# A change to a kernel

A Trainium2 kernel in raw Bass. Each change is traced through the code before it is run; then its result is given, and at the end why.

## The inputs

From the reference program:

~~~python
D_MODEL = 1024
BATCH = 1
SEQ = 1024
DEPTH = 1
DEC_BATCH = 1
DEC_SEQ = 32
PAST_LEN = 256
CHUNK = 64
HEAD_DIM = 64
A_HEADS = D_MODEL // (2 * HEAD_DIM)
A_KV_HEADS = max(1, A_HEADS // 4)
WINDOW = 128
A_PREV_CHUNKS = -(-WINDOW // CHUNK)
A_ROWS = A_PREV_CHUNKS * CHUNK
B_HEADS = D_MODEL // (2 * HEAD_DIM)
B_PREV_CHUNKS = 8
B_ROWS = B_PREV_CHUNKS * CHUNK
REL_CLIP = 128
ROT_DIM = HEAD_DIM // 4
ROPE_THETA = 500000.0
N_GROUPS = 4
EXPERTS_PER_GROUP = 8
TOP_K = 2
EXPERT_FF = D_MODEL // 4
RMS_EPS = 1e-6
MASK_VALUE = -1e30
A_Q = A_HEADS * HEAD_DIM
A_KV = A_KV_HEADS * HEAD_DIM
B_W = B_HEADS * HEAD_DIM
IN_SPLITS = (A_Q, A_Q + A_KV, A_Q + 2 * A_KV, A_Q + 2 * A_KV + B_W, A_Q + 2 * A_KV + 2 * B_W)
IN_WIDTH = A_Q + 2 * A_KV + 3 * B_W
MIX_WIDTH = A_Q + B_W
kernel_name = 'hymba_swa_sink_chunkband_hmoe_step'
~~~

The reference program's inputs, by name, type and shape:

~~~text
x_prompt: float32 [1, 1024, 1024]
x_sample: float32 [1, 32, 1024]
cache_a_k: float32 [1, 1, 128, 2, 64]
cache_a_v: float32 [1, 1, 128, 2, 64]
cache_b_k: float32 [1, 1, 256, 8, 64]
cache_b_v: float32 [1, 1, 256, 8, 64]
norm1: float32 [1, 1024]
w_in: float32 [1, 1024, 2304]
q_norm_a: float32 [1, 64]
k_norm_a: float32 [1, 64]
q_norm_b: float32 [1, 64]
k_norm_b: float32 [1, 64]
sinks_a: float32 [1, 8]
rel_bias_b: float32 [1, 8, 257]
out_norm_a: float32 [1, 512]
out_norm_b: float32 [1, 512]
w_out: float32 [1, 1024, 1024]
norm2: float32 [1, 1024]
w_router_group: float32 [1, 1024, 4]
b_router_group: float32 [1, 4]
w_router_expert: float32 [1, 4, 1024, 8]
b_router_expert: float32 [1, 4, 8]
w_gate: float32 [1, 4, 8, 1024, 256]
w_up: float32 [1, 4, 8, 1024, 256]
w_down: float32 [1, 4, 8, 256, 1024]
~~~

## The kernel

This version passes the check below. Parts that the changes do not touch are left out, as marked.

~~~python
import numpy as np
import concourse.bass as bass
from concourse import mybir
from contextlib import ExitStack
F32 = mybir.dt.float32
BF16 = mybir.dt.bfloat16
I32 = mybir.dt.int32
ALU = mybir.AluOpType
ACT = mybir.ActivationFunctionType
AXX = mybir.AxisListType.X
D = 1024
P = 128
KD = D // P
SEQ, DEC = 1024, 32
NT = SEQ // P + 1
ROWS = NT * P
HD = 64
HEADS = 8
CACHE_A, CACHE_B = 128, 256
EPS = 1e-6
NG, NE, FF = 4, 32, 256
NR = NG + NE
NBLOCK = 48
NINFO = NBLOCK + 3
KW = 5 * P
EW = 2 * KD * FF + 2 * D
W_PART = ((0, KD * FF), (KD * FF, 2 * KD * FF), (2 * KD * FF, EW))
FAR = 1 << 20
BIG = 1e30
CHUNK = (512, 256, 512, 512, 512)
Z_BANK = (0, 1, 2, 3, 1)
CHUNK_AT = (0, 4096, 6144, 10240, 14336)
class Chain:
    def __init__(self, eng, sem):
        self.eng, self.sem, self.base, self.k, self.i, self.per = eng, sem, 0, 0, None, 0
    def enter(self, i, per):
        self.i, self.per, self.k, self.base = i, per, 0, self.base + self.k
    def leave(self, times):
        assert self.k == self.per, (self.k, self.per)
        self.base, self.k, self.i = self.base + times * self.per, 0, None
    def link(self, ins):
        ins.then_inc(self.sem, 1)
        self.k += 1
        v = self.base + self.k
        v = v if self.i is None else self.i * self.per + v
        self.eng.wait_ge(self.sem, v)
def tile_keys(t):
    if t == NT - 1:
        return ([(ROWS, CACHE_A), (SEQ, DEC)], [(ROWS, CACHE_B), (SEQ, DEC)])
    a, b = max(0, t - 1), max(0, t - 4)
    return ([(a * P, (t + 1 - a) * P)], [(b * P, (t + 1 - b) * P)])
def build(nc, d, o):
    ctx = ExitStack()
    with ctx:
        def sem(name):
            return ctx.enter_context(nc.semaphore(name))
        arena = ctx.enter_context(nc.sbuf_tensor("arena", [P, 52700], F32))
        ps = ctx.enter_context(nc.psum_tensor("ps", [P, 8 * 512], F32))
        top = [0]
        def place(n, at=None):
            a = top[0] if at is None else at
            if at is None:
                top[0] += n
            assert a + n <= 52700, (a, n)
            return arena[:, a:a + n]
# ... lines 66 to 69 left out
        sinks = place(HEADS)
# ... lines 71 to 75 left out
        negm = place(2 * 16).rearrange("p (b c) -> p b c", b=2)
        mx = place(2)
        psum_e = place(2 * 16).rearrange("p (b c) -> p b c", b=2)
        esink = place(HEADS)
        rden = place(16)
# ... lines 81 to 87 left out
        qt = place(NT * D).rearrange("p (t g c) -> p t g c", t=NT, g=8)
        row = qt.rearrange("p t g c -> p t (g c)")
# ... lines 90 to 92 left out
        KC = ROWS + CACHE_B
        ktb = place(4 * KC).rearrange("p (g c) -> p g c", g=4)
        KCA = ROWS + CACHE_A
        kta = place(KCA)
# ... lines 97 to 129 left out
        def rt(n):
            return place(NT * n).rearrange("p (t c) -> p t c", t=NT)
        gmx, gsum, gp, idx, v1, v2, e12 = (rt(1) for _ in range(7))
        w12 = rt(2)
# ... lines 134 to 153 left out
        dtop = [free_from]
        def dplace(n):
            dtop[0] += n
            return place(n, dtop[0] - n)
        wx = [dplace(EW) for _ in range(4)][::-1]
        assert rtop <= free_from + 2 * EW
        xg = dplace(4 * D).rearrange("p (b c) -> p b c", b=4)
        xgt = dplace(2 * D).rearrange("p (b k c) -> p b k c", b=2, k=KD)
        yb = dplace(4 * D).rearrange("p (b c) -> p b c", b=4)
        sil = dplace(FF).rearrange("p (b c) -> p b c", b=2)
        hd = dplace(FF).rearrange("p (b c) -> p b c", b=2)
        hdt = dplace(FF).rearrange("p (b c) -> p b c", b=2)
        def bank(n, a=0, b=512):
            return ps[:, n * 512 + a:n * 512 + b]
        o_ps = bank(5)
        SCORES_AT = (0, 512)
        h2d = nc.dram_tensor("h2_rows", [ROWS, D], F32).ap()
        s_const = sem("constants_loaded")
        s_win = [sem(f"w_in{c}_loaded") for c in range(5)]
        s_xt = [sem(f"xt{j}_loaded") for j in range(2)]
        s_xr = [sem(f"xrow{j}_loaded") for j in range(2)]
        s_cache = sem("caches_loaded")
        s_mask = sem("masks_loaded")
        s_bload = sem("bias_loaded")
        s_cload = sem("stage_c_weights_loaded")
        s_xc = [sem(f"residual{j}_loaded") for j in range(2)]
        s_rload = sem("routing_constants_loaded")
        s_xg = sem("xt_scaled")
        s_eps = sem("eps_ready")
        s_ss26 = sem("head_squares_summed")
        s_rs26 = sem("head_rstd_ready")
        s_ssx = sem("x_squares_summed")
        s_rsx = sem("x_rstd_ready")
        s_z = sem("z_chunks_made")
        s_zev = sem("z_chunks_copied")
        s_zn = sem("z_normed")
        s_tr = sem("z_transposed")
        s_tea = sem("transposes_copied_by_act")
        s_tev = sem("transposes_copied_by_dve")
        s_qk = sem("scores_made")
        s_sp = sem("scores_biased")
        s_p = sem("probs_ready")
        s_pt = sem("probs_transposed")
        s_ptv = sem("probs_t_copied_by_dve")
        s_pta = sem("probs_t_copied_by_act")
        s_pv = sem("heads_summed")
        s_es = sem("sinks_exp")
        s_nsk = sem("sinks_shifted")
        s_on = sem("mixer_out_divided")
        s_so = sem("mixer_squares_summed")
        s_og = sem("mixer_out_normed")
        s_t1 = sem("mixer_out_transposed")
        s_ota = sem("ot_copied_by_act")
        s_otv = sem("ot_copied_by_dve")
        s_op = sem("out_projected")
# ... lines 209 to 231 left out
        s_x2o = sem("residual_stored")
        s_w = [[sem(f"expert{j}_{part}_loaded") for part in ("half0", "half1", "down")] for j in range(4)]
        s_g = [sem(f"rows_gathered{j}") for j in range(4)]
        s_gi = sem("indices_copied")
# ... lines 236 to 238 left out
        s_xv = sem("rows_t_copied_by_dve")
        s_gu = sem("gate_up_made")
        s_sil = sem("silu_ready")
        s_h = sem("hidden_ready")
        s_ht = sem("hidden_transposed")
        s_hta = sem("hidden_t_copied")
        s_y = sem("expert_out_made")
        s_ya = sem("expert_out_copied_by_act")
        s_yv = sem("expert_out_copied_by_dve")
        s_add = sem("expert_out_added")
        s_kv = sem("states_stored")
        s_dve = sem("dve_own")
        s_act = sem("act_own")
        s_pool = sem("pool_own")
        C_TR, C_H = 5, 3
        units = [(t, m, h) for t in range(NT) for h in range(HEADS) for m in (0, 1)]
        NU = len(units)
        def unit_info(u):
            t, m, h = units[u]
            segs = tile_keys(t)[m]
            tiles, c = [], 0
            for col, n in segs:
                for k in range(0, n, P):
                    tiles.append((c + k, (col + k) // P, min(P, n - k)))
                c += n
            return t, m, h, segs, tiles, c
        def stat_at(m, h):
            return h // 4 * 8 + m * 4 + h % 4
        def first_bias(t, m):
            if t == NT - 1:
                return 0 if m == 0 else 2 * P
            return ((1 - min(t, 1)) if m == 0 else (4 - min(t, 4))) * P
        def pieces(do, u):
            for t in (u // 16 - 2, u // 16 - 1):
                if 0 <= t < NT:
                    do(t, u - 16 * (t + 1))
        block = ctx.enter_context(nc.Block())
        @block.sync
        def _(sp_):
            def load_x(t, j):
                sp_.dma_start(xt[:, j], d["xT"][t]).then_inc(s_xt[j], 16)
                sp_.dma_start(xr[:, j], d["x"][t]).then_inc(s_xr[j], 16)
            load_x(0, 0)
# ... lines 282 to 299 left out
            sp_.wait_ge(s_zev, 5 + 5 * NT)
            sp_.dma_start(o["kb_p"], ktb[:, :, SEQ - 512:SEQ]).then_inc(s_kv, 16)
            sp_.dma_start(o["ka_p"], kta[:, SEQ - P:SEQ]).then_inc(s_kv, 16)
            sp_.dma_start(o["vb_p"], vb[:, 4:8, :]).then_inc(s_kv, 16)
            sp_.dma_start(o["va_p"], va[:, 7, :]).then_inc(s_kv, 16)
            sp_.dma_start(o["kb_s"], ktb[:, :, SEQ:SEQ + DEC]).then_inc(s_kv, 16)
            sp_.dma_start(o["ka_s"], kta[:, SEQ:SEQ + DEC]).then_inc(s_kv, 16)
            sp_.dma_start(o["vb_s"], vb[0:DEC, 8, :]).then_inc(s_kv, 16)
            sp_.dma_start(o["va_s"], va[0:DEC, 8, :]).then_inc(s_kv, 16)
            def store_rows(t):
                sp_.wait_ge(s_x2, 2 * (t + 1))
                sp_.dma_start(o["y"][t * P:(t + 1) * P, :], row[:, t]).then_inc(s_x2o, 16)
                sp_.wait_ge(s_h2, t + 1)
                sp_.dma_start(h2d[t * P:(t + 1) * P, :], h2[:, t % 2]).then_inc(s_h2o[t % 2], 16)
            for t in range(NT):
# ... lines 315 to 317 left out
                if t >= 1:
                    store_rows(t - 1)
            sp_.wait_ge(s_pv, NU)
            sp_.wait_ge(s_kv, 16 * 8)
            for dst, name in ((c_tri32, "tri32"), (c_steps, "steps"), (c_block, "block"), (c_iota, "iota")):
                sp_.dma_start(dst, d[name].partition_broadcast(P)).then_inc(s_rload, 16)
            for dst, name in ((c_valid, "valid"), (c_far, "far"), (c_token, "token"), (tri, "tri"), (ones, "ones")):
                sp_.dma_start(dst, d[name]).then_inc(s_rload, 16)
            sp_.dma_start(c_row, d["row"].partition_broadcast(P)).then_inc(s_rload, 16)
            sp_.dma_start(c_part, d["part"]).then_inc(s_rload, 16)
            store_rows(NT - 1)
            sp_.wait_ge(s_ctl, 1)
            nb = sp_.value_load(ctl[0:1, NINFO:NINFO + 1], min_val=17, max_val=NBLOCK)
            with sp_.Fori(0, NBLOCK // 4) as i:
                for j in range(4):
                    with sp_.If(i * 4 + j < nb):
# ... lines 334 to 338 left out
                        for part, (c0, c1) in enumerate(W_PART):
                            sp_.dma_start(wx[j][:, c0:c1], d["wexp"][bass.ds(e, 1), :, c0:c1].rearrange("a p c -> p (a c)")
                                          ).then_inc(s_w[j][part], 16)
        @block.gpsimd
        def _(pool):
# ... lines 344 to 346 left out
            def scale_x(wait, j):
                pool.wait_ge(s_xt[j], wait)
                nc.gpsimd.tensor_tensor(xt[:, j], xt[:, j], gain, ALU.mult).then_inc(s_xg, 1)
            scale_x(16, 0)
            with pool.Fori(0, 4) as i:
                scale_x(i * 16 + 16, 1)
                scale_x(i * 16 + 32, 0)
            pool.wait_ge(s_pv, NU)
            pool.wait_ge(s_rv, NT)
            pool.wait_ge(s_h2o[0], 16 * 5)
# ... lines 357 to 366 left out
            def gather(b, j):
                chain.link(nc.gpsimd.tensor_copy(gidx[:, j:j + 1], slot_token[:, bass.ds(b, 1)]))
                pool.sem_inc(s_gi, 1)
                pool.indirect_dma_start(
                    out=xg[:, j], out_offset=None, in_=h2d,
                    in_offset=bass.IndirectOffsetOnAxis(ap=gidx[:, j:j + 1], axis=0),
                    bounds_check=row_bound, oob_is_err=False).then_inc(s_g[j], 16)
            for b in range(3):
                gather(b, b)
            with pool.Fori(0, NBLOCK // 4) as i:
                chain.enter(i, 8)
                for j in range(4):
                    b = i * 4 + j
                    with pool.If(b < nb):
# ... lines 381 to 387 left out
                        pool.indirect_dma_start(
                            out=o["y"], out_offset=bass.IndirectOffsetOnAxis(ap=sidx[:, j % 2:j % 2 + 1], axis=0),
                            in_=yb[:, j], in_offset=None, bounds_check=row_bound,
                            oob_is_err=False, compute_op=ALU.add).then_inc(s_add, 16)
            added = pool.value_load(ctl[0:1, NINFO + 1:NINFO + 2], min_val=16, max_val=16 * (NBLOCK + 4))
            pool.wait_ge(s_add, added)
            pool.wait_ge(s_kv, 16 * 8)
        @block.scalar
        def _(act):
            for c in range(5):
                act.dma_start(w_in[:, CHUNK_AT[c]:CHUNK_AT[c] + KD * CHUNK[c]],
                              d["w_in"][:, CHUNK_AT[c]:CHUNK_AT[c] + KD * CHUNK[c]]).then_inc(s_win[c], 16)
                if c == 0:
# ... lines 401 to 403 left out
                    act.dma_start(rope, d["rope"]).then_inc(s_const, 16)
                    act.dma_start(sinks, d["sinks"].partition_broadcast(P)).then_inc(s_const, 16)
                    act.dma_start(rbias, d["rbias"].partition_broadcast(P)).then_inc(s_const, 16)
            act.dma_start(maska, d["maska"]).then_inc(s_mask, 16)
            act.dma_start(maskb, d["maskb"]).then_inc(s_mask, 16)
            act.dma_start(ktb[:, :, ROWS:], d["ckb"]).then_inc(s_cache, 16)
            act.dma_start(kta[:, ROWS:], d["cka"]).then_inc(s_cache, 16)
            act.dma_start(vb[:, NT:, :], d["cvb"]).then_inc(s_cache, 16)
            act.dma_start(va[:, NT, :], d["cva"]).then_inc(s_cache, 16)
# ... lines 413 to 415 left out
            def rstd(out, ms):
                chain.link(nc.scalar.activation(out, ms, ACT.Ln, bias=eps))
                return nc.scalar.activation(out, out, ACT.Exp, scale=-0.5)
# ... lines 419 to 421 left out
            def square_x(wait, sq1, j):
                act.wait_ge(s_xr[j], wait)
                nc.scalar.activation(xr[:, j], xr[:, j], ACT.Square, scale=D ** -0.5,
                                     accum_out=ssx[:, j:j + 1]).then_inc(s_ssx, 5)
                act.wait_ge(s_ssx, sq1)
                rstd(rsx[:, j:j + 1], ssx[:, j:j + 1]).then_inc(s_rsx, 1)
# ... lines 428 to 440 left out
            def heads_rstd(t1):
                act.wait_ge(s_ss26, t1)
                rstd(rs26, ss26).then_inc(s_rs26, 1)
            def transposes_out(t4, tt, col):
                act.wait_ge(s_tr, t4 + C_TR + 1)
                q = qt[:, tt, 0:4, :] if isinstance(tt, int) else qt[:, bass.ds(tt, 1), 0:4, :].rearrange("p a g c -> p (a g) c")
                nc.scalar.activation(q, bank(5).rearrange("p (g c) -> p g c", g=4), ACT.Copy,
                                     scale=HD ** -0.5).then_inc(s_tea, 1)
                act.wait_ge(s_tr, t4 + C_TR + 2)
                nc.scalar.activation(ktb[:, :, bass.ds(col, P)], bank(6).rearrange("p (g c) -> p g c", g=4),
                                     ACT.Copy).then_inc(s_tea, 1)
# ... lines 452 to 463 left out
            def copy_pt(u):
                _, _, _, _, tiles, _ = unit_info(u)
                cut = (len(tiles) + 1) // 2
                act.wait_ge(s_pt, u + 1)
                rest = tiles[cut:]
                if not rest:
                    act.sem_inc(s_pta, 1)
                    return
                if u >= 2:
                    act.wait_ge(s_pv, u - 1)
                c0 = cut * P
                full = [x for x in rest if x[2] == P]
                ins = None
                if full:
                    c1 = c0 + len(full) * P
                    ins = nc.scalar.activation(pt[:, u % 2, c0:c1], bank(4, 0, c1 - c0), ACT.Copy)
                    c0 = c1
                if len(full) < len(rest):
                    n = rest[-1][2]
                    ins = nc.scalar.activation(pt[0:n, u % 2, c0:c0 + P], bank(4, len(full) * P, len(full) * P + P)[0:n],
                                               ACT.Copy)
                ins.then_inc(s_pta, 1)
            def squares_out(t):
                act.wait_ge(s_on, 2 * (t + 1))
                if t >= 1:
                    act.wait_ge(s_og, 2 * t)
                for m in range(2):
                    ins = nc.scalar.activation(junk[:, 512 * m:512 * m + 512], row[:, t, 512 * m:512 * m + 512], ACT.Square,
                                               scale=512 ** -0.5, accum_out=sso[:, m:m + 1])
                chain.link(ins)
                rstd(rso, sso).then_inc(s_so, 1)
            def act_pieces(t, g):
                if g == 6:
                    act.wait_ge(s_t1, 2 * t + 1)
                    nc.scalar.activation(ot[:, 0:4], bank(6).rearrange("p (g c) -> p g c", g=4), ACT.Copy).then_inc(s_ota, 1)
                if g == 15:
                    act.wait_ge(s_x2, 2 * (t + 1))
                    chain.link(nc.scalar.activation(junk, row[:, t], ACT.Square, scale=D ** -0.5, accum_out=ss2))
                    rstd(rs2, ss2).then_inc(s_s2, 1)
                if g == 18:
                    act.wait_ge(s_t2, 2 * t + 1)
                    nc.scalar.activation(h2t[:, 0:4], bank(6).rearrange("p (g c) -> p g c", g=4), ACT.Copy).then_inc(s_h2a, 1)
            for u in range(NU):
                t, m, h, segs, tiles, width = unit_info(u)
                k = u % 16
                if u >= 3:
                    copy_pt(u - 3)
                act.wait_ge(s_sp, u + 1)
                c = stat_at(m, h)
                nc.scalar.activation(sp[:, u % 4, 0:width], sp[:, u % 4, 0:width], ACT.Exp,
                                     bias=negm[:, t % 2, c:c + 1], accum_out=psum_e[:, t % 2, c:c + 1]).then_inc(s_p, 1)
                if k % 8 == 7:
                    half = k // 8
                    act.wait_ge(s_nsk, 2 * t + half + 1)
                    part = esink[:, 4 * half:4 * half + 4]
                    nc.scalar.activation(part, part, ACT.Exp).then_inc(s_es, 1)
                if k == 3 and t >= 1:
                    squares_out(t - 1)
                pieces(act_pieces, u)
            for u in range(NU - 3, NU):
                copy_pt(u)
            squares_out(NT - 1)
            for u in range(NU, NU + 22):
                pieces(act_pieces, u)
            for n, (t0, t1) in enumerate(((0, NT - 1), (NT - 1, NT))):
                act.wait_ge(s_gx, n + 1)
                nc.scalar.activation(gex[:, t0:t1], gex[:, t0:t1], ACT.Exp).then_inc(s_gxe, 1)
                act.wait_ge(s_v12, n + 1)
                nc.scalar.activation(e12[:, t0:t1], e12[:, t0:t1], ACT.Exp).then_inc(s_v12e, 1)
            act.sem_inc(s_ya, 1)
# ... lines 534 to 536 left out
            def rows_t_out(b3, jj):
                act.wait_ge(s_bx, b3)
                nc.scalar.activation(xgt[:, jj, 0:4], bank(2).rearrange("p (g c) -> p g c", g=4), ACT.Copy).then_inc(s_xa, 1)
            def hidden_t_out(made, f):
                act.wait_ge(s_ht, made)
                nc.scalar.activation(hdt[:, f], bank((4, 7)[f], 0, P), ACT.Copy).then_inc(s_hta, 1)
# ... lines 543 to 558 left out
        def _(dve):
# ... lines 560 to 563 left out
            def norm_z(t5, tt, t1, j):
# ... lines 565 to 569 left out
                link(nc.vector.tensor_reduce(ss26, sqh, AXX, ALU.add))
                nc.vector.tensor_scalar(ss26, ss26, 1.0 / HD, None, ALU.mult).then_inc(s_ss26, 1)
                dve.wait_ge(s_rs26, t1)
                link(nc.vector.tensor_tensor(sqh, zh, rs26.unsqueeze(2).broadcast_to([P, 26, HD]), ALU.mult))
# ... lines 574 to 577 left out
                rp = rope[:, tt, :] if isinstance(tt, int) else rope[:, bass.ds(tt, 1), :].rearrange("p a c -> p (a c)")
                cos = rp[:, 0:8].unsqueeze(1).broadcast_to([P, 10, 8])
                sin = rp[:, 8:16].unsqueeze(1).broadcast_to([P, 10, 8])
                x1, x2 = zh[:, 0:10, 0:8], zh[:, 0:10, 8:16]
                tmp = sqh[:, 0:10]
                nc.vector.tensor_tensor(tmp[:, :, 0:8], x1, cos, ALU.mult)
                nc.vector.tensor_tensor(tmp[:, :, 8:16], x2, sin, ALU.mult)
                nc.vector.tensor_tensor(tmp[:, :, 16:24], x2, cos, ALU.mult)
                link(nc.vector.tensor_tensor(tmp[:, :, 24:32], x1, sin, ALU.mult))
                nc.vector.tensor_tensor(x1, tmp[:, :, 0:8], tmp[:, :, 8:16], ALU.subtract)
                nc.vector.tensor_tensor(x2, tmp[:, :, 16:24], tmp[:, :, 24:32], ALU.add).then_inc(s_zn, 1)
            def transposes_out(t4, tt, col):
                dve.wait_ge(s_tr, t4 + C_TR + 3)
                q = qt[:, tt, 4:8, :] if isinstance(tt, int) else qt[:, bass.ds(tt, 1), 4:8, :].rearrange("p a g c -> p (a g) c")
                nc.vector.tensor_scalar(q, bank(7).rearrange("p (g c) -> p g c", g=4), HD ** -0.5, None,
                                        ALU.mult).then_inc(s_tev, 1)
                dve.wait_ge(s_tr, t4 + C_TR + 4)
                nc.vector.tensor_copy(kta[:, bass.ds(col, P)], bank(4, 0, P)).then_inc(s_tev, 1)
            norm_z(0, 0, 1, 0)
            with dve.Fori(0, 4) as i:
# ... lines 598 to 605 left out
            def copy_pt(u):
                _, _, _, _, tiles, _ = unit_info(u)
                cut = (len(tiles) + 1) // 2
                dve.wait_ge(s_pt, u + 1)
                if u >= 2:
                    dve.wait_ge(s_pv, u - 1)
                full = [x for x in tiles[:cut] if x[2] == P]
                assert len(full) == cut
                nc.vector.tensor_copy(pt[:, u % 2, 0:cut * P], bank(3, 0, cut * P)).then_inc(s_ptv, 1)
            def reciprocals(t, half):
                dve.wait_ge(s_p, 16 * t + 8 * (half + 1))
                dve.wait_ge(s_es, 2 * t + half + 1)
                s8 = psum_e[:, t % 2, 8 * half:8 * half + 8]
                r8 = rden[:, 8 * half:8 * half + 8]
                nc.vector.tensor_copy(r8[:, 4:8], s8[:, 4:8])
                link(nc.vector.tensor_tensor(r8[:, 0:4], s8[:, 0:4], esink[:, 4 * half:4 * half + 4], ALU.add))
                link(nc.vector.reciprocal(r8, r8))
            def divide(t, half):
                dve.wait_ge(s_pv, 16 * t + 8 * (half + 1))
                for m in range(2):
                    a, c = 512 * m + 256 * half, 8 * half + 4 * m
                    ins = nc.vector.tensor_tensor(row[:, t, a:a + 256].rearrange("p (h c) -> p h c", c=HD),
                                                  o_ps[:, 256 * m:256 * m + 256].rearrange("p (h c) -> p h c", c=HD),
                                                  rden[:, c:c + 4].unsqueeze(2).broadcast_to([P, 4, HD]), ALU.mult)
                ins.then_inc(s_on, 1)
            def norm_out(t):
                dve.wait_ge(s_so, t + 1)
                if t == 0:
                    dve.wait_ge(s_cload, 16 * 4)
                for m in range(2):
                    part = row[:, t, 512 * m:512 * m + 512]
                    nc.vector.scalar_tensor_tensor(part, part, rso[:, m:m + 1], g_o[:, 512 * m:512 * m + 512],
                                                   ALU.mult, ALU.mult).then_inc(s_og, 1)
            def dve_pieces(t, g):
                if g == 6:
                    dve.wait_ge(s_t1, 2 * t + 2)
                    nc.vector.tensor_copy(ot[:, 4:8], bank(7).rearrange("p (g c) -> p g c", g=4)).then_inc(s_otv, 1)
                if g in (11, 15):
                    n = (g - 11) // 4
                    dve.wait_ge(s_op, 2 * t + n + 1)
                    if n == 0:
                        dve.wait_ge(s_xc[t % 2], 16 * (t // 2 + 1))
                    nc.vector.tensor_tensor(row[:, t, 512 * n:512 * n + 512], bank(6 + n),
                                            xc[:, t % 2, 512 * n:512 * n + 512], ALU.add).then_inc(s_x2, 1)
                if g == 16:
                    dve.wait_ge(s_s2, t + 1)
                    if t >= 2:
                        dve.wait_ge(s_h2o[t % 2], 16 * (t // 2))
                        dve.wait_ge(s_t2, 2 * (t - 1))
                    nc.vector.scalar_tensor_tensor(h2[:, t % 2], row[:, t], rs2, g2, ALU.mult, ALU.mult).then_inc(s_h2, 1)
                if g == 18:
                    dve.wait_ge(s_t2, 2 * t + 2)
                    nc.vector.tensor_copy(h2t[:, 4:8], bank(7).rearrange("p (g c) -> p g c", g=4)).then_inc(s_h2v, 1)
                if g == 20:
                    dve.wait_ge(s_r, t + 1)
                    nc.vector.tensor_copy(lt[0:NR], bank(6, 0, P)[0:NR]).then_inc(s_lt, 1)
                if g == 21:
                    dve.wait_ge(s_lg, t + 1)
                    nc.vector.tensor_tensor(logits[:, t], bank(7, 0, NR), rbias, ALU.add).then_inc(s_rv, 1)
            for u in range(NU):
                t, m, h, segs, tiles, width = unit_info(u)
                k = u % 16
                c = stat_at(m, h)
                if t == 0 and m == 1:
                    if h == 0:
                        dve.wait_ge(s_bload, 16)
                    link(nc.vector.tensor_tensor(bm[:, h], bm[:, h], maskb, ALU.add))
                if u >= 3:
                    copy_pt(u - 3)
                dve.wait_ge(s_qk, u + 1)
                if u >= 4:
                    dve.wait_ge(s_pt, u - 3)
                b0 = first_bias(t, m)
                at = SCORES_AT[m]
                add = bm[:, h, b0:b0 + width] if m else maska[:, b0:b0 + width]
                link(nc.vector.tensor_tensor_reduce(
                    out=sp[:, u % 4, 0:width], in0=ps[:, at:at + width], in1=add, scale=1.0,
                    scalar=sinks[:, h:h + 1] if m == 0 else -3e38, op0=ALU.add, op1=ALU.max,
                    accum_out=mx[:, u % 2:u % 2 + 1]))
                nc.vector.tensor_scalar(negm[:, t % 2, c:c + 1], mx[:, u % 2:u % 2 + 1], -1.0, None,
                                        ALU.mult).then_inc(s_sp, 1)
                if k == 11:
                    divide(t, 0)
                if k == 3 and t >= 1:
                    divide(t - 1, 1)
                if k == 4 and t >= 1:
                    norm_out(t - 1)
                if k % 8 == 7:
                    half = k // 8
                    dve.wait_ge(s_sp, u + 1)
                    nc.vector.tensor_tensor(esink[:, 4 * half:4 * half + 4], sinks[:, 4 * half:4 * half + 4],
                                            negm[:, t % 2, 8 * half:8 * half + 4], ALU.add).then_inc(s_nsk, 1)
                if k == 9:
                    reciprocals(t, 0)
                if k == 1 and t >= 1:
                    reciprocals(t - 1, 1)
                pieces(dve_pieces, u)
            for u in range(NU - 3, NU):
                copy_pt(u)
            reciprocals(NT - 1, 1)
            divide(NT - 1, 1)
            norm_out(NT - 1)
            for u in range(NU, NU + 8):
                pieces(dve_pieces, u)
            dve.wait_ge(s_rload, 16 * 11)
            tt_, ts_, red = nc.vector.tensor_tensor, nc.vector.tensor_scalar, nc.vector.tensor_reduce
            def wide(x, n):
                return x.broadcast_to([P, x.shape[1], n])
            def top_one(values, best, scratch, at, hot, iota, n):
                link(red(best, values, AXX, ALU.max))
                link(tt_(scratch, values, wide(best, n), ALU.is_lt))
                link(ts_(scratch, scratch, 1000.0, None, ALU.mult))
                link(tt_(scratch, scratch, iota, ALU.add))
                link(red(at, scratch, AXX, ALU.min))
                link(tt_(hot, iota, wide(at, n), ALU.is_equal))
            def choose(t0, t1):
                dve.wait_ge(s_rv, t1)
# ... lines 723 to 725 left out
                gl, el = logit[:, :, 0:NG], logit[:, :, NG:NR]
                iota4 = c_iota[:, 0:NG].unsqueeze(1).broadcast_to([P, n, NG])
                iota32 = c_iota.unsqueeze(1).broadcast_to([P, n, NE])
                top_one(gl, gmx_, geq_, idx_, goh_, iota4, NG)
                tt_(gex_, gl, wide(gmx_, NG), ALU.subtract).then_inc(s_gx, 1)
                link(ts_(geq_, goh_, BIG, -BIG, ALU.mult, ALU.add))
                e4 = el.rearrange("p t (g e) -> p t g e", g=NG)
                m4 = m32_.rearrange("p t (g e) -> p t g e", g=NG)
                for g in range(NG):
                    ins = tt_(m4[:, :, g], e4[:, :, g], wide(goh_[:, :, g:g + 1], 8), ALU.mult)
                link(ins)
                for g in range(NG):
                    ins = tt_(m4[:, :, g], m4[:, :, g], wide(geq_[:, :, g:g + 1], 8), ALU.add)
                link(ins)
                top_one(m32_, v1_, eq_, idx_, oh1_, iota32, NE)
# ... lines 741 to 744 left out
                link(tt_(eq_, oh1_, oh2_, ALU.add))
                tt_(mb[:, t0:t1], eq_, wide(c_valid[:, t0:t1].unsqueeze(2), NE), ALU.mult).then_inc(s_mb, 1)
            choose(0, NT - 1)
            for u in range(NU + 8, NU + 22):
# ... lines 749 to 758 left out
            link(ts_(cmpb, incl, c_part, None, ALU.is_le))
            red(bexp, cmpb, AXX, ALU.add).then_inc(s_bx1, 1)
            dve.wait_ge(s_bx2, 1)
            link(ts_(ctlf[0:1, 0:NINFO], ps[0:1, 512:512 + NINFO], NE - 1.0, None, ALU.min))
# ... lines 763 to 785 left out
            for n0, n1 in ((0, NT - 1), (NT - 1, 2 * NT)):
                n = n1 - n0
                def pairs(x, c):
                    return x.rearrange("p t k -> p (t k)")[:, n0:n1].unsqueeze(2).broadcast_to([P, n, c])
# ... lines 790 to 792 left out
                tt_(in_block[:, n0:n1, 0], hot, pairs(c_token, NINFO), ALU.mult)
                tt_(in_block[:, n0:n1, 1], hot, pairs(w12, NINFO), ALU.mult).then_inc(s_in, 1)
            dve.wait_ge(s_tab, 1)
            ts_(slot_token, bank(1, 0, NINFO), float(FAR), None, ALU.add)
# ... lines 797 to 801 left out
            def rows_t_out(b3, jj):
                dve.wait_ge(s_bx, b3)
                nc.vector.tensor_copy(xgt[:, jj, 4:8], bank(3).rearrange("p (g c) -> p g c", g=4)).then_inc(s_xv, 1)
            rows_t_out(3, 0)
            with dve.Fori(0, NBLOCK // 4) as i:
                for j in range(4):
                    b = i * 4 + j
                    with dve.If(b < nb):
                        gate = slot_weight[:, bass.ds(b, 1)]
                        for f in range(2):
                            dve.wait_ge(s_sil, i * 8 + (2 * j + f + 1))
                            nc.vector.scalar_tensor_tensor(hd[:, f], bank(f, P, 2 * P), gate,
                                                           sil[:, f], ALU.mult, ALU.mult).then_inc(s_h, 1)
                        rows_t_out(i * 4 + (j + 4), (j + 1) % 2)
                        dve.wait_ge(s_y, i * 8 + (2 * j + 10))
# ... lines 817 to 819 left out
        def _(pe):
            mm = nc.tensor.matmul
            pe.sem_inc(s_z, 1)
            pe.sem_inc(s_tr, C_TR)
            pe.sem_inc(s_y, 8)
            pe.sem_inc(s_bx, 2)
            def project(t5, t1, j, first=False):
                pe.wait_ge(s_xg, t1)
                for c in range(5):
                    if first:
                        pe.wait_ge(s_win[c], 16)
                    pe.wait_ge(s_zev, t5 + {1: 5, 4: 7}.get(c, c + 1))
                    for k in range(KD):
                        a = CHUNK_AT[c] + k * CHUNK[c]
                        ins = mm(bank(Z_BANK[c], 0, CHUNK[c]), xt[:, j, k, :], w_in[:, a:a + CHUNK[c]],
                                 start=(k == 0), stop=(k == KD - 1))
                    ins.then_inc(s_z, 1)
            def transposes(t2, t1, j):
                pe.wait_ge(s_zn, t1)
                for c0, n, bk, at, freed, v in ((0, 4, 5, 0, s_tea, 1), (1152, 4, 6, 0, s_tea, 2),
                                                (640, 4, 7, 0, s_tev, 1), (512, 1, 4, 0, s_tev, 2)):
                    pe.wait_ge(freed, t2 + v)
                    for g in range(n):
                        ins = nc.tensor.transpose(bank(bk, at + g * P, at + g * P + P), z[:, j, c0 + g * P:c0 + g * P + P], ident)
                    ins.then_inc(s_tr, 1)
            project(0, 1, 0, first=True)
            pe.wait_ge(s_const, 16 * 6)
            with pe.Fori(0, 4) as i:
                for j in range(2):
                    project(i * 10 + 5 * (j + 1), i * 2 + (j + 2), 1 - j)
                    transposes(i * 4 + 2 * j, i * 2 + (j + 1), j)
            transposes(2 * (NT - 1), NT, 0)
            def scores(u):
                if u >= NU:
                    return
                t, m, h, segs, tiles, width = unit_info(u)
                if u >= 2:
                    pe.wait_ge(s_sp, u - 1)
                half, g = (h // 4, h % 4) if m == 0 else (h % 2, 4 + h // 2)
                a = half * HD
                q = qt[a:a + HD, t, g, :]
                kt = kta[a:a + HD] if m == 0 else ktb[a:a + HD, g - 4]
                out0 = SCORES_AT[m]
                c, runs = 0, []
                for col, n in segs:
                    k = 0
                    while k < n:
                        at = out0 + c + k
                        step = min(n - k, 512 - at % 512)
                        runs.append((at, step, col + k))
                        k += step
                    c += n
                for at, step, col in runs:
                    ins = mm(ps[:, at:at + step], q, kt[:, col:col + step], start=True, stop=True)
                ins.then_inc(s_qk, 1)
            def transpose_probs(u):
                t, m, h, segs, tiles, width = unit_info(u)
                pe.wait_ge(s_p, u + 1)
                if u >= 1:
                    pe.wait_ge(s_ptv, u)
                    pe.wait_ge(s_pta, u)
                cut = (len(tiles) + 1) // 2
                for i, (c, _, n) in enumerate(tiles):
                    dst = bank(3, i * P, i * P + P) if i < cut else bank(4, (i - cut) * P, (i - cut) * P + P)
                    ins = nc.tensor.transpose(dst[0:n], sp[:, u % 4, c:c + n], ident)
                ins.then_inc(s_pt, 1)
            def values(u):
                t, m, h, segs, tiles, width = unit_info(u)
                pe.wait_ge(s_ptv, u + 1)
                pe.wait_ge(s_pta, u + 1)
                if u % 8 == 0 and u >= 8:
                    pe.wait_ge(s_on, u // 8)
                at = 256 * m + h % 4 * HD
                for i, (c, vt, n) in enumerate(tiles):
                    v = va[0:n, vt, (h // 4) * HD:(h // 4 + 1) * HD] if m == 0 else vb[0:n, vt, h * HD:(h + 1) * HD]
                    ins = mm(o_ps[:, at:at + HD], pt[0:n, u % 2, i * P:i * P + P], v,
                             start=(i == 0), stop=(i == len(tiles) - 1))
                ins.then_inc(s_pv, 1)
            def pe_pieces(t, g):
                if g == 5:
                    pe.wait_ge(s_og, 2 * (t + 1))
                    if t >= 1:
                        pe.wait_ge(s_lt, t)
                    for c in range(KD):
                        if c == 4 and t >= 1:
                            pe.wait_ge(s_rv, t)
                        ins = nc.tensor.transpose(bank(6 + c // 4, c % 4 * P, c % 4 * P + P), row[:, t, c * P:c * P + P], ident)
                        if c % 4 == 3:
                            ins.then_inc(s_t1, 1)
                if 7 <= g < 15:
# ... lines 910 to 914 left out
                    for c in range(2 * quarter, 2 * quarter + 2):
                        ins = mm(bank(6 + n), ot[:, c], w_out[:, c, 512 * n:512 * n + 512], start=(c == 0), stop=(c == KD - 1))
                    if quarter == 3:
                        ins.then_inc(s_op, 1)
# ... lines 919 to 921 left out
                        ins = nc.tensor.transpose(bank(6 + c // 4, c % 4 * P, c % 4 * P + P), h2[:, t % 2, c * P:c * P + P], ident)
                        if c % 4 == 3:
                            ins.then_inc(s_t2, 1)
                if g == 19:
                    pe.wait_ge(s_h2a, t + 1)
                    pe.wait_ge(s_h2v, t + 1)
                    for c in range(KD):
                        ins = mm(bank(6, 0, P)[0:NR], wr[:, c], h2t[:, c], start=(c == 0), stop=(c == KD - 1))
                    ins.then_inc(s_r, 1)
                if g == 20:
                    pe.wait_ge(s_lt, t + 1)
                    nc.tensor.transpose(bank(7, 0, NR), lt[0:NR], ident[0:NR, 0:NR]).then_inc(s_lg, 1)
            pe.wait_ge(s_cache, 16 * 4)
            scores(0)
            for u in range(NU):
                scores(u + 1)
                if u >= 2:
                    transpose_probs(u - 2)
                if u >= 3:
                    values(u - 3)
                pieces(pe_pieces, u)
            for u in range(NU, NU + 3):
                if u < NU + 2:
                    transpose_probs(u - 2)
                values(u - 3)
            for u in range(NU, NU + 22):
                pieces(pe_pieces, u)
            pe.wait_ge(s_mb, 2)
            pe.wait_ge(s_rv, NT)
            for t in range(NT):
                for s in range(t + 1):
                    mm(ps[:, t * NE:t * NE + NE], tri if s == t else ones, mb[:, s], start=(s == 0), stop=(s == t))
            for s in range(NT):
                ins = mm(ps[:, NT * NE:NT * NE + NE], ones, mb[:, s], start=(s == 0), stop=(s == NT - 1))
            ins.then_inc(s_cum, 1)
            pe.wait_ge(s_bx1, 1)
            mm(ps[0:1, 512:512 + P], bexp, ident, start=True, stop=True).then_inc(s_bx2, 1)
            for n in range(2 * NT):
                if n in (0, NT - 1):
                    pe.wait_ge(s_in, 1 if n == 0 else 2)
                ins = mm(bank(1, 0, 2 * NINFO), in_row[:, n], in_block[:, n].rearrange("p a c -> p (a c)"),
                         start=(n == 0), stop=(n == 2 * NT - 1))
            ins.then_inc(s_tab, 1)
            pe.wait_ge(s_slot, 1)
            nb = pe.value_load(ctl[0:1, NINFO:NINFO + 1], min_val=17, max_val=NBLOCK)
            def rows_t(wait, jj):
                pe.wait_ge(s_g[jj], wait)
                for g in range(8):
                    ins = nc.tensor.transpose(bank(2 + g // 4, g % 4 * P, g % 4 * P + P), xg[:, jj, g * P:g * P + P], ident)
                ins.then_inc(s_bx, 1)
            def hidden_t(made, f):
                pe.wait_ge(s_h, made)
                nc.tensor.transpose(bank((4, 7)[f], 0, P), hd[:, f], ident).then_inc(s_ht, 1)
# ... lines 975 to 1003 left out
INS = ["xT", "x", "w_in", "g1", "ident", "g64", "rope", "sinks", "rbias", "ckb", "cka", "cvb", "cva", "bias", "maskb",
       "maska", "g_o", "w_out", "g2", "wr", "tri32", "steps", "block", "iota", "valid", "far", "token", "row", "part",
       "tri", "ones", "wexp"]
OUTS = {"y": [ROWS, D], "ka_p": [P, P], "va_p": [P, P], "kb_p": [P, 4, 512], "vb_p": [P, 4, 512],
        "ka_s": [P, DEC], "va_s": [DEC, P], "kb_s": [P, 4, DEC], "vb_s": [DEC, 512]}
def kernel(**inputs):
# ... lines 1010 to 1014 left out
    L = {}
# ... lines 1016 to 1072 left out
    for name in INS:
        arr = np.ascontiguousarray(L[name])
        arrays["in_" + name] = arr
        d[name] = nc.dram_tensor("in_" + name, arr.shape, mybir.dt.from_np(arr.dtype), kind="ExternalInput").ap()
    for name, shape in OUTS.items():
        o[name] = nc.dram_tensor("out_" + name, shape, F32, kind="ExternalOutput").ap()
# ... lines 1079 to 1081 left out
    def keys_b(k, n):
        return np.ascontiguousarray(k.transpose(2, 1, 0)).reshape(1, 1, n, 8, HD)
# ... lines 1084 to 1089 left out
~~~

## The check

Each version is built for the chip and then run in the instruction-level simulator with its race detector on. The run must end, and the outputs must be finite and agree with the reference within bounds. A version can fail by a data race, a semaphore race, a deadlock, NaN or inf, wrong values, a read of memory that it has not written, or a refusal by the build. The simulator fills memory that was never written with NaN and refuses most reads of bytes that still belong to an earlier tile. The race detector takes semaphore waits and drains, with what follows from them, as order. Queue order serves between TensorE's matmuls and transposes, except in the row-tile case below; on another engine it does not order a compute instruction's write after an earlier compute instruction's read, whatever the distance. It also counts as data races, when nothing orders them, two engines on one PSUM bank and 32-partition quadrant, reads included; two matmuls from different row tiles of one tiling mode into one bank and quadrant; and two Pool instructions in which different Q7 cores both read or both write the same 16 partitions, the cores being counted from each operand's start partition. A wait on an engine's compute instruction covers its earlier compute instructions. Most reads of SBUF or PSUM bytes last written under another tensor's name are refused, padding included.

## Change 1, to the kernel above

~~~diff
--- before.py
+++ after.py
@@ -166,7 +166,8 @@
         def bank(n, a=0, b=512):
             return ps[:, n * 512 + a:n * 512 + b]
         o_ps = bank(5)
-        SCORES_AT = (0, 512)
+        def scores_at(u, width):
+            return 0 if u % 2 == 0 else 1024 - max(0, width - 512)
         h2d = nc.dram_tensor("h2_rows", [ROWS, D], F32).ap()
         s_const = sem("constants_loaded")
         s_win = [sem(f"w_in{c}_loaded") for c in range(5)]
@@ -190,7 +191,8 @@
         s_tr = sem("z_transposed")
         s_tea = sem("transposes_copied_by_act")
         s_tev = sem("transposes_copied_by_dve")
-        s_qk = sem("scores_made")
+        s_qk = [sem("scores0_made"), sem("scores1_made")]
+        s_fifth = sem("fifth_key_tile_scored")
         s_sp = sem("scores_biased")
         s_p = sem("probs_ready")
         s_pt = sem("probs_transposed")
@@ -251,7 +253,7 @@
         s_act = sem("act_own")
         s_pool = sem("pool_own")
         C_TR, C_H = 5, 3
-        units = [(t, m, h) for t in range(NT) for h in range(HEADS) for m in (0, 1)]
+        units = [(t, m, (j + 4 * s, 2 * j + s)[m]) for t in range(NT) for j in range(4) for m in (0, 1) for s in (0, 1)]
         NU = len(units)
         def unit_info(u):
             t, m, h = units[u]
@@ -263,7 +265,9 @@
                 c += n
             return t, m, h, segs, tiles, c
         def stat_at(m, h):
-            return h // 4 * 8 + m * 4 + h % 4
+            return h // 4 * 8 + 4 + h % 4 if m else h % 4 // 2 * 8 + h // 4 * 2 + h % 2
+        def sink_part(x, half):
+            return x.rearrange("p (s h) -> p s h", s=2)[:, :, 2 * half:2 * half + 2]
         def first_bias(t, m):
             if t == NT - 1:
                 return 0 if m == 0 else 2 * P
@@ -515,7 +519,7 @@
                 if k % 8 == 7:
                     half = k // 8
                     act.wait_ge(s_nsk, 2 * t + half + 1)
-                    part = esink[:, 4 * half:4 * half + 4]
+                    part = sink_part(esink, half)
                     nc.scalar.activation(part, part, ACT.Exp).then_inc(s_es, 1)
                 if k == 3 and t >= 1:
                     squares_out(t - 1)
@@ -618,15 +622,21 @@
                 s8 = psum_e[:, t % 2, 8 * half:8 * half + 8]
                 r8 = rden[:, 8 * half:8 * half + 8]
                 nc.vector.tensor_copy(r8[:, 4:8], s8[:, 4:8])
-                link(nc.vector.tensor_tensor(r8[:, 0:4], s8[:, 0:4], esink[:, 4 * half:4 * half + 4], ALU.add))
+                link(nc.vector.tensor_tensor(r8[:, 0:4].rearrange("p (s h) -> p s h", s=2),
+                                             s8[:, 0:4].rearrange("p (s h) -> p s h", s=2), sink_part(esink, half), ALU.add))
                 link(nc.vector.reciprocal(r8, r8))
             def divide(t, half):
                 dve.wait_ge(s_pv, 16 * t + 8 * (half + 1))
                 for m in range(2):
-                    a, c = 512 * m + 256 * half, 8 * half + 4 * m
-                    ins = nc.vector.tensor_tensor(row[:, t, a:a + 256].rearrange("p (h c) -> p h c", c=HD),
-                                                  o_ps[:, 256 * m:256 * m + 256].rearrange("p (h c) -> p h c", c=HD),
-                                                  rden[:, c:c + 4].unsqueeze(2).broadcast_to([P, 4, HD]), ALU.mult)
+                    c = 8 * half + 4 * m
+                    out = row[:, t, 512 * m:512 * m + 512]
+                    if m == 0:
+                        out = out.rearrange("p (s h c) -> p s h c", s=2, c=HD)[:, :, 2 * half:2 * half + 2]
+                    else:
+                        out = out.rearrange("p (a s h c) -> p a s h c", a=2, s=2, c=HD)[:, half]
+                    ins = nc.vector.tensor_tensor(out, o_ps[:, 256 * m:256 * m + 256].rearrange("p (s h c) -> p s h c", s=2, c=HD),
+                                                  rden[:, c:c + 4].rearrange("p (s h) -> p s h", s=2).unsqueeze(3).broadcast_to([P, 2, 2, HD]),
+                                                  ALU.mult)
                 ins.then_inc(s_on, 1)
             def norm_out(t):
                 dve.wait_ge(s_so, t + 1)
@@ -672,11 +682,11 @@
                     link(nc.vector.tensor_tensor(bm[:, h], bm[:, h], maskb, ALU.add))
                 if u >= 3:
                     copy_pt(u - 3)
-                dve.wait_ge(s_qk, u + 1)
+                dve.wait_ge(s_qk[u % 2], u // 2 + 1)
                 if u >= 4:
                     dve.wait_ge(s_pt, u - 3)
                 b0 = first_bias(t, m)
-                at = SCORES_AT[m]
+                at = scores_at(u, width)
                 add = bm[:, h, b0:b0 + width] if m else maska[:, b0:b0 + width]
                 link(nc.vector.tensor_tensor_reduce(
                     out=sp[:, u % 4, 0:width], in0=ps[:, at:at + width], in1=add, scale=1.0,
@@ -693,8 +703,9 @@
                 if k % 8 == 7:
                     half = k // 8
                     dve.wait_ge(s_sp, u + 1)
-                    nc.vector.tensor_tensor(esink[:, 4 * half:4 * half + 4], sinks[:, 4 * half:4 * half + 4],
-                                            negm[:, t % 2, 8 * half:8 * half + 4], ALU.add).then_inc(s_nsk, 1)
+                    nc.vector.tensor_tensor(sink_part(esink, half), sink_part(sinks, half),
+                                            negm[:, t % 2, 8 * half:8 * half + 4].rearrange("p (s h) -> p s h", s=2),
+                                            ALU.add).then_inc(s_nsk, 1)
                 if k == 9:
                     reciprocals(t, 0)
                 if k == 1 and t >= 1:
@@ -849,29 +860,41 @@
                     project(i * 10 + 5 * (j + 1), i * 2 + (j + 2), 1 - j)
                     transposes(i * 4 + 2 * j, i * 2 + (j + 1), j)
             transposes(2 * (NT - 1), NT, 0)
+            wide = [u for u in range(0, NU, 2) if unit_info(u)[5] > 512]
+            fifths = {u: n + 1 for n, u in enumerate(wide)}
             def scores(u):
                 if u >= NU:
                     return
-                t, m, h, segs, tiles, width = unit_info(u)
                 if u >= 2:
-                    pe.wait_ge(s_sp, u - 1)
-                half, g = (h // 4, h % 4) if m == 0 else (h % 2, 4 + h // 2)
-                a = half * HD
-                q = qt[a:a + HD, t, g, :]
-                kt = kta[a:a + HD] if m == 0 else ktb[a:a + HD, g - 4]
-                out0 = SCORES_AT[m]
-                c, runs = 0, []
-                for col, n in segs:
-                    k = 0
-                    while k < n:
-                        at = out0 + c + k
-                        step = min(n - k, 512 - at % 512)
-                        runs.append((at, step, col + k))
-                        k += step
-                    c += n
-                for at, step, col in runs:
-                    ins = mm(ps[:, at:at + step], q, kt[:, col:col + step], start=True, stop=True)
-                ins.then_inc(s_qk, 1)
+                    pe.wait_ge(s_sp, u)
+                runs = []
+                for v in (u, u + 1):
+                    t, m, h, segs, tiles, width = unit_info(v)
+                    c = scores_at(v, width)
+                    for col, n in segs:
+                        k = 0
+                        while k < n:
+                            step = min(n - k, 512 - c % 512)
+                            runs.append((v, c, step, col + k))
+                            c, k = c + step, k + step
+                first = [r for r in runs if r[0] == u]
+                second = [r for r in runs if r[0] == u + 1]
+                if width > 512:
+                    first, second = first[::-1], second[::-1]
+                for a, b in zip(first, second):
+                    for v, at, step, col in (a, b):
+                        t, m, h = units[v]
+                        g = h % 4 if m == 0 else h // 2
+                        r = v % 2 * HD
+                        q = qt[r:r + HD, t, 4 * m + g, :]
+                        kt = kta[r:r + HD] if m == 0 else ktb[r:r + HD, g]
+                        if at // 512 == 1 and v % 2 == 1:
+                            pe.wait_ge(s_fifth, fifths[u])
+                        ins = mm(ps[:, at:at + step], q, kt[:, col:col + step], start=True, stop=True)
+                        if at // 512 == 1 and v % 2 == 0:
+                            ins.then_inc(s_fifth, 1)
+                        if (v, at, step, col) in (first[-1], second[-1]):
+                            ins.then_inc(s_qk[v % 2], 1)
             def transpose_probs(u):
                 t, m, h, segs, tiles, width = unit_info(u)
                 pe.wait_ge(s_p, u + 1)
@@ -889,7 +912,7 @@
                 pe.wait_ge(s_pta, u + 1)
                 if u % 8 == 0 and u >= 8:
                     pe.wait_ge(s_on, u // 8)
-                at = 256 * m + h % 4 * HD
+                at = stat_at(m, h) % 8 * HD
                 for i, (c, vt, n) in enumerate(tiles):
                     v = va[0:n, vt, (h // 4) * HD:(h // 4 + 1) * HD] if m == 0 else vb[0:n, vt, h * HD:(h + 1) * HD]
                     ins = mm(o_ps[:, at:at + HD], pt[0:n, u % 2, i * P:i * P + P], v,
@@ -934,12 +957,13 @@
             pe.wait_ge(s_cache, 16 * 4)
             scores(0)
             for u in range(NU):
-                scores(u + 1)
                 if u >= 2:
                     transpose_probs(u - 2)
                 if u >= 3:
                     values(u - 3)
                 pieces(pe_pieces, u)
+                if u % 2 == 1:
+                    scores(u + 1)
             for u in range(NU, NU + 3):
                 if u < NU + 2:
                     transpose_probs(u - 2)
~~~

### Trace

1. The hunks, in order.
- `SCORES_AT` becomes `scores_at`: an even unit starts at PSUM column 0, an odd unit at `1024 - max(0, width - 512)`. Banks 0, 1, 2.
- `s_qk` splits by parity; `s_fifth` is new.
- `units` is reordered: k = 4j + 2m + s.
- `stat_at` changes for m = 0; `sink_part` is a new view of `esink` and `sinks`.
- ScalarE takes the sink Exp through `sink_part`.
- `reciprocals` and `divide` use (s h) views of `rden`, `psum_e`, `o_ps`, `row`.
- VectorE waits `s_qk[u % 2] >= u // 2 + 1` and reads at `scores_at`.
- The sink shift uses the new views.
- `scores(u)` issues units u and u + 1 interleaved, on row tiles 0 and 64.
- `values` writes `o_ps` at `stat_at(m, h) % 8 * HD`.
- `scores(u + 1)` moves to the end of odd trips.

2. Unit order. k = 0..7 gives (m, h) = (0,0), (0,4), (1,0), (1,1), (0,1), (0,5), (1,2), (1,3). `r = v % 2 * HD` equals 64·s. The old half was `h // 4` for m = 0 and `h % 2` for m = 1; both equal s. The group `4 * m + g` equals the old g. The wait on `s_bload` sits at m = 1, h = 0, which is u = 2, still the first unit with m = 1.

3. Do the statistics line up? For m = 0, heads 0, 1, 4, 5 map to columns 0, 1, 2, 3 and heads 2, 3, 6, 7 to 8..11. For m = 1, heads 0..3 map to 4..7 and heads 4..7 to 12..15. Units k = 0..7 fill columns 0..7, so the waits `s_p >= 16t + 8(half + 1)` cover the right half. `sink_part(x, 0)` lists heads 0, 1, 4, 5, the order of `negm[..., 0:4]`. In `divide`, m = 0 writes head 4s + 2·half + h from `o_ps` slot 2s + h; m = 1 writes head 4a + 2s + h from slot 4 + 2s + h. Both match `values`. The views have at most three free dimensions and keep dim 0 as the partitions.

4. `row` aliases `qt`. Does `divide(t, 0)` at k = 11 overwrite queries still needed? For m = 0 it now writes columns 0:128 (group 0) and 256:384 (group 2); for m = 1 columns 512:768 (groups 4, 5). Group 0 is read by k = 0, 1; group 2 by k = 8, 9; groups 4, 5 by k = 2, 3, 6, 7. At k = 11 VectorE has passed `dve.wait_ge(s_qk[1], ...)` for unit 11, which covers all those matmuls. Groups 3 and 7, read at k = 12..15, are untouched until `divide(t - 1, 1)` in the next tile.

5. Widths. m = 0: 128 at t = 0, 256 at t = 1..7, 160 at t = 8. m = 1: 128, 256, 384, 512 at t = 0..3, 640 at t = 4..7, 288 at t = 8. With width up to 512 the even unit lies in bank 0 and the odd unit in bank 2, so `at // 512 == 1` never holds and `fifths[u]` is not looked up. At t = 8, m = 1 the runs are (0, 256), (1024, 256), (256, 32), (1280, 32): each row tile keeps its own bank.

6. Reuse between pairs. `pe.wait_ge(s_sp, u)` holds `scores(u)` until VectorE has read units u − 2 and u − 1. The read of u − 1 waited on `s_qk[1]`, the last matmul of the earlier pair, so every earlier score matmul is also ordered. `scores(0)` newly writes bank 2, a `Z_BANK` entry; the release goes through `s_zn`, and the waits in norm_z and chunks_out that decide it are left out.

7. The first wide pair is t = 4, k = 2: u = 66, segment (0, 640), `fifths[66] = 1`. Even runs are (0, 512), (512, 128). Odd runs start at 896: step min(640, 512 − 384) = 128, giving (896, 128), (1024, 512). After reversal TensorE issues:
- unit 66, columns 512:640, bank 1, row tile 0, increments `s_fifth` to 1;
- unit 67, columns 1024:1536, bank 2, row tile 64;
- unit 66, columns 0:512, bank 0, increments `s_qk[0]` to 34;
- wait `s_fifth >= 1`, then unit 67, columns 896:1024, bank 1, increments `s_qk[1]` to 34.
The two row tiles that share bank 1 are ordered by `s_fifth`. No matmul carries two increments, and each semaphore has one engine incrementing it.

8. What holds VectorE's read of unit 66? It reads `ps[:, 0:640]`, so banks 0 and 1 on all 128 partitions. Its wait is `s_qk[0] >= 34`, met by the third matmul; that covers the first three and not the fourth. The other waits in that trip before the read are `s_pt >= 64` and `s_pv >= 62` in `copy_pt(63)`, and `s_pt >= 63`. `transpose_probs(63)` is issued in TensorE trip 65 and `values(61)` in trip 64, both before `scores(66)` at the end of trip 65. The pieces VectorE ran up to trip 65 wait on TensorE pieces also issued before `scores(66)`. So nothing places the fourth matmul before the read.

9. The other direction. The fourth matmul waits only on `s_fifth`, and the pair on `s_sp >= 66`, which is unit 65's read. Unit 66's read raises `s_sp` to 67, awaited first by `scores(68)`. So TensorE writes bank 1, columns 896:1024, 128 partitions, unordered against VectorE reading bank 1, columns 512:640. The Trainium skill, "PSUM — Partial Sum Buffer", states that two engines on one bank and quadrant collide even at disjoint columns. The check counts the pair as a data race. It recurs at k = 2, 6, 10, 14 for t = 4..7, sixteen pairs.

10. Can a hang come first? TensorE trip u needs `s_ptv >= u − 2`, raised by `copy_pt(u - 3)` at the head of VectorE trip u, before its `s_qk` wait. `scores(u + 1)` needs `s_sp >= u + 1`, from unit u, scored one pair earlier. `values(8)` in trip 11 needs `s_on >= 1` from `divide(0, 0)` at k = 11; unit 11 was scored at the end of trip 9, and `values(7)` ran in trip 10. `values(16)` in trip 19 needs `divide(0, 1)` at u = 19, scored after trip 17. The g = 20 piece waits on `s_lt` from the same trip, whose scores are already issued. The last call `scores(144)` returns at `u >= NU`, with each `s_qk` at 72 as unit 143 requires. Part of pe_pieces is left out; the printed waits form no cycle.

11. Weighing. Indices, aliasing, counts and progress hold through t = 3, and no SBUF space is added. The first fault is the bank 1 pair at u = 66: the write of unit 67's first key tile against the read of unit 66. No wait orders them on any schedule, so the race detector should report a PSUM bank conflict there, before any output is compared.

Verdict before the run: it fails with a data race (chance of passing: 4 in 100).

### Result

The version failed with a data race.

~~~text
PsumBankConflict: PSUM bank conflict (core 0): DVE READ(ps) and the earlier PE WRITE(ps) both use PSUM bank 1, partitions 0-31, and nothing orders them: the earlier instruction is PE instruction #929 and engine DVE is only synchronized with PE instructions through #928.
Prior Instruction I-5091 :  PE Matmult wait:S[fifth_key_tile_scored]>=1 out=[dt.float32@ps_set+896:[[4096, 128], [1, 128]]] in=[dt.float32@arena_set+3384141:[[52700, 64], [1, 128]], dt.float32@arena_set+3378637:[[52700, 64], [1, 128]]] start_tensor_calc=True stop_tensor_calc=True tile_size=(64, 128) tile_position=(64, 0)  update:S[scores1_made]++1
Current Instruction I-2776 : DVE TENSOR_TENSOR_REDUCE_ADD_MAX wait:S[probs_transposed]>=63 out=[dt.float32@arena_set+39757:[[52700, 128], [1, 640]], dt.float32@arena_set+993:[[52700, 128], [1, 1]]] in=[dt.float32@ps_set:[[4096, 128], [1, 640]], dt.float32@arena_set+25165:[[52700, 128], [1, 640]], -300000000000000000000000000000000000000, 1] isa_opcode=174 verify=True op_name=TENSOR_TENSOR_REDUCE_ADD_MAX rd1_en=True subdim=0 shape=CustomDveShape.TTSS imm2=0.0 row=1 perf_max=0 stateful=False 
~~~

## Trying a fix

Steps 8 and 9 of the trace found this fault. I-5091, PE #929, is unit 67's write from column 896; I-2776 is unit 66's 640-column read. VectorE reaches only #928 through `s_qk[0]`, so a wide even read has to wait for `s_qk[1]`.

~~~diff
--- before.py
+++ after.py
@@ -683,5 +683,5 @@
                 if u >= 3:
                     copy_pt(u - 3)
-                dve.wait_ge(s_qk[u % 2], u // 2 + 1)
+                dve.wait_ge(s_qk[1 if width > 512 else u % 2], u // 2 + 1)
                 if u >= 4:
                     dve.wait_ge(s_pt, u - 3)
~~~

For unit 66 the wait becomes `s_qk[1] >= 34`, raised by the pair's fourth matmul, so it covers all four bank 1 and 2 writes as well as bank 0. The same line serves all sixteen wide pairs. The fourth matmul waits only for TensorE's own `s_fifth`, so no cycle arises, and the next increment of `s_qk[1]` still follows VectorE's read through `s_sp`. The remaining risk is a later fault in left-out lines or in the final tile. Chance of passing: 90 in 100.

The patched version passed the check.

The run confirms that the one-line wait closes the reported pair and that no further fault stands in the simulator; the patched version was not run on a chip. It cures the fault and gives up only the overlap that was the conflict. "has to wait" is too strong: issuing #929 before unit 66's bank 0 matmul would also serve. In the forecast, three of the four writes reach banks 1 and 2, one bank 0.

## Why change 1 failed

The rule comes from the Trainium skill, "PSUM — Partial Sum Buffer": two engines that access one bank and 32-partition quadrant at the same time collide even at disjoint columns.

A 640-column read stood in the passing kernel too. There `SCORES_AT = (0, 512)` kept m = 0, at most 256 wide, in bank 0 and m = 1 in banks 1 and 2, so neighbouring units shared no bank.

On a chip (not run) an overlap in time would raise `PSUM_COLLISION` and could hand the read wrong scores, as the skill page states.

The trace in hindsight. Steps 8 and 9 decided it: they name the pair that the message reports by the right cause.

Step 9 has one false phrase, "awaited first by `scores(68)`". The value 67 of `s_sp` is awaited by ScalarE's `act.wait_ge(s_sp, u + 1)` for unit 66; `scores(68)` waits for 68. The finding does not depend on it.

Steps 6, 8 and 10 rested partly on left-out lines of norm_z, chunks_out and pe_pieces. The message bears out step 8. The patched version, which changes only one wait, settles the bank 2 release and the hang question in the simulator. The trace named no second fault.

To carry over. When a change moves two units' matmul outputs in PSUM, compute the banks each one reaches at the largest width. For a bank and 32-partition quadrant that both reach, check that the reader's wait covers its own matmuls, and that the other unit's matmul there is also ordered, either before the read or after it.
